# A change to a kernel

A Trainium2 kernel in raw Bass. Each change is traced through the code before it is run; then its result is given, and at the end why.

## The inputs

From the reference program:

~~~python
D_MODEL = 1024
BATCH = 1
SEQ = 256
DEPTH = 2
N_EVEN = (DEPTH + 1) // 2
N_ODD = DEPTH // 2
POOL_WINDOWS = (2, 4, 8, 16)
POOL_GROUPS = 4
POOL_WIDTH = D_MODEL // 2
POOL_GDIM = POOL_WIDTH // POOL_GROUPS
SGU_GROUPS = 4
SGU_WIDTH = D_MODEL // 2
SGU_GDIM = SGU_WIDTH // SGU_GROUPS
SGU_CHUNK = 128
EVEN_IN = POOL_WIDTH + 2 * SGU_WIDTH
EVEN_MIX = POOL_WIDTH + SGU_WIDTH
NSA_HEADS = 8
NSA_KV_GROUPS = 2
NSA_HPG = NSA_HEADS // NSA_KV_GROUPS
NSA_HEAD_DIM = 64
NSA_WIDTH = NSA_HEADS * NSA_HEAD_DIM
NSA_KV_WIDTH = NSA_KV_GROUPS * NSA_HEAD_DIM
CMP_BLOCK = 32
CMP_STRIDE = 16
CMP_HIDDEN = 128
SEL_BLOCK = 64
SEL_TOPK = 16
WINDOW = 512
Q_BLOCK = 128
FORCE_SCORE = 1.0e4
ROPE_THETA = 500000.0
ROPE_DIM = NSA_HEAD_DIM // 4
RET_HEADS = 4
RET_HEAD_DIM = 128
RET_WIDTH = RET_HEADS * RET_HEAD_DIM
RET_CHUNK = 128
RET_THETA = 10000.0
ODD_IN = NSA_WIDTH + 6 * NSA_KV_WIDTH + 3 * NSA_HEADS + 4 * RET_WIDTH
ODD_MIX = NSA_WIDTH + RET_WIDTH
NEG_INF = -1.0e30
N_MOD = 9
def setup_inputs(seed=0):
    out = dict(first_inputs(seed))
    for name, value in second_inputs(seed + 1).items():
        if name != "x":
            out[name + "_2"] = value
    return out
def setup_inputs(seed=0):
    import zlib
    import numpy as np
    out = dict(_drawn_inputs(seed))
    spreads = {}
    factors = {'ev_sgu_ln_g': 2.706,
     'ev_sgu_ln_b': 6.956,
     'od_cmp_k_pos': 8.0,
     'norm_g_2': 4.208,
     'da_subln_2': 8.0,
     'ga_q_norm_2': 8.0,
     'ga_k_norm_2': 8.0}
    for name, (base, spread) in spreads.items():
        noise = np.random.default_rng([zlib.crc32(name.encode()), seed]).standard_normal(out[name].shape)
        drawn = base * np.exp(spread * noise) if base else spread * noise
        out[name] = __import__('jax').numpy.asarray(drawn.astype(out[name].dtype))
    for name, factor in factors.items():
        out[name] = (out[name] * factor).astype(out[name].dtype)
    return out
~~~

## The kernel

This version passes the check below. Parts that the changes do not touch are left out, as marked.

~~~python
from collections import namedtuple
from contextlib import ExitStack
import numpy as np
import concourse.bass as bass
from concourse import mybir
P = 128
D = 1024
KD = D // P
T = 256
T2 = 2 * T
F = 2816
KF = F // P
# ... lines 13 to 32 left out
    for seg, (blocks, size, tiles) in enumerate(SEGMENTS):
# ... lines 34 to 61 left out
VEC_COLS = {}
# ... lines 63 to 68 left out
    VEC_COLS[_name] = (_at, _n)
# ... lines 70 to 81 left out
Mark = namedtuple("Mark", "sem n")
def build(nc, A, out):
    fp32, f32r, i32 = mybir.dt.float32, mybir.dt.float32r, mybir.dt.int32
    ACT, ALU, AX = mybir.ActivationFunctionType, mybir.AluOpType, mybir.AxisListType.X
    MUL, ADD, SUB = ALU.mult, ALU.add, ALU.subtract
    ds = bass.ds
    with ExitStack() as ctx:
        def sb(name, shape, dt=fp32):
            return ctx.enter_context(nc.sbuf_tensor(name, shape, dt))
        H = sb("H", [P, KD, T2])
        HN = [sb("HN_hi", [P, KD, T2], f32r), sb("HN_lo", [P, KD, T2], f32r)]
        Y = sb("Y", [P, KD, T2])
        WHI = [sb(f"whi{s}", [P, BLK], f32r) for s in range(2)]
        with ExitStack() as g:
            RAW = [g.enter_context(nc.sbuf_tensor(f"raw{s}", [P, BLK], fp32)) for s in range(SLOTS)]
        WLO = [sb(f"wlo{s}", [P, BLK], f32r) for s in range(SLOTS)]
        TMP = [sb(f"tmp{s}", [P, T2]) for s in range(2)]
        HALVES = [sb("half0", [P, 2 * T2]), sb("half1", [P, 2 * T2])]
        SQ = [HALVES[1][:, s * T2:(s + 1) * T2] for s in range(2)]
        ACC = sb("acc", [P, T2])
# ... lines 102 to 108 stand in the diff
                 g.enter_context(nc.sbuf_tensor("G_lo", [P, KF, T2], f32r))]
        ARENA = sb("ARENA", [P, 2 * KF * T2])
        BANK = [ctx.enter_context(nc.psum_tensor(f"bank{n}", [P, 512], fp32)) for n in range(8)]
# ... lines 112 to 118 stand in the diff
        block = ctx.enter_context(nc.Block())
        def vec(name, a=0, n=None):
            at, size = VEC_COLS[name]
            return VEC[:, at + a:at + (size if n is None else a + n)]
        ident, ones = vec("ident"), vec("ones")
        def carve():
            at = [0]
# ... lines 126 to 140 left out
        def program(pe=None, act=None, dve=None, pool=None, sp=None):
            count = dict.fromkeys(names, 0)
            NV, NS, NT, NG = nc.vector, nc.scalar, nc.tensor, nc.gpsimd
            def up(name, n=1):
                count[name] += n
                return Mark(sems[name], count[name])
            def now(name):
                return Mark(sems[name], count[name])
# ... lines 149 to 184 left out
                        holds[slot] = ("tile_done", DONE[base + b])
# ... lines 186 to 214 left out
                                sp.wait_ge(sems["tile_done"], lin(DONE, base + b + j - SLOTS, i))
# ... lines 216 to 222 left out
                            holds[(base + b - SLOTS + j) % SLOTS] = ("tile_done", DONE[base + b - SLOTS + j])
# ... lines 224 to 237 left out
                        .then_inc(sems["w_lo"], 1)
            def product(out, n, col, wk, x, k, kx, N, w, xp, start, stop):
                return NT.matmul(out[:, 0:N], (WHI[n % 2], WLO[n % SLOTS])[w][:, k * wk + col:k * wk + col + P],
                                 x[xp][:, kx, 0:N], start=start, stop=stop)
            def three(bank, N, n, x, col, kt, wk, x0=0, start=True, stop=True):
                steps = [(a, b, k) for a, b in ((0, 0), (0, 1), (1, 0)) for k in range(kt)]
# ... lines 244 to 293 stand in the diff
                if act:
                    def body(i, n):
# ... lines 296 to 315 stand in the diff
                dve.wait_ge(sems[f"half_in{h % 2}"], i * 16 * 2 * gemv + 16 * (base + gemv * t + h // 2 + 1))
                if h % 2 == 0:
                    need = base + gemv * t + h // 2 - 1
                    if need > 0:
                        dve.wait_ge(sems["ada_red"], i * 2 * gemv + need)
                for k in range(4):
                    for s in range(2):
                        at = 16 * (base + gemv * t) + 8 * h + 2 * k + s
# ... lines 324 to 331 left out
            def gemv_reduce(i, t, gemv, base):
                for a in range(gemv):
                    b = gemv * t + a
                    pe.wait_ge(sems["ada_sum"], i * 32 * gemv + 16 * (base + b + 1))
                    for m in range(2):
                        for s in range(2):
                            mm = NT.matmul(BANK[7][:, ds(i * 8 * gemv + (4 * b + 2 * m + s), 1)],
                                           (ACC, DIAG)[b % 2][:, s * T + m * P:s * T + (m + 1) * P], ones[:, 0:1],
                                           start=True, stop=True)
                    mm.then_inc(sems["ada_red"], 1)
            def adaln_gain(L, j, which, mods):
                row, n = 3 * j + 1 + which, 2 * j + which
                mod = MOD[:, 72 * L + 8 * row:72 * L + 8 * row + 8, :]
# ... lines 345 to 375 stand in the diff
                    if (GU // 2 - 1) * gemv < planned:
                        gemv_reduce(0, GU // 2 - 1, gemv, base)
# ... lines 378 to 380 left out
                            act.wait_ge(sems["tile_done"], i * 8 + (DONE[n] - 1 + m))
# ... lines 382 to 384 left out
                        act.wait_ge(sems["tile_done"], lin(DONE, n + 1, i))
# ... lines 386 to 401 left out
                            dve.wait_ge(sems["tile_done"], i * 8 + (DONE[n + 1] - 1 + m))
# ... lines 403 to 415 left out
                if planned:
                    blocks = planned
                    up("ada_sum", 16 * blocks)
                    reduced, kept, halves_done = up("ada_red", blocks), up("ada_out"), now("ada_sum")
                    first = 2 * GEMV_AT[seg]
                    if on(dve, reduced):
                        NV.tensor_tensor(MOD[:, first:first + 2 * blocks, :], BANK[7][:, 0:4 * blocks].rearrange("p (a s) -> p a s", s=2),
                                         vec("ada_b")[:, first:first + 2 * blocks].unsqueeze(2).to_broadcast([P, 2 * blocks, 2]), ADD)\
                            .then_inc(kept.sem, 1)
                    for L, j, which in GAINS_AFTER[seg]:
# ... lines 426 to 432 stand in the diff
                    pe.wait_ge(hidden.sem, hidden.n - 2)
                    def body(i, n):
                        m = (n - n1) // 2
                        if m >= 2 or not isinstance(i, int):
                            pe.wait_ge(sems["evac"], i * 2 + (e1 + m - 1))
                        for s in range(2):
                            pe.wait_ge(sems["w_lo"], lin(range(1, NBLK + 1), n + s, i))
                            if m == 0 and s == 1:
# ... lines 441 to 465 stand in the diff
                    return False
                for m in marks:
                    if m is not None:
                        eng.wait_ge(*m)
                return True
            def bcast(ap, *shape):
                return ap.to_broadcast([P, *shape])
            filling = {}
            def fill_begin(seg, bank, *free):
                filling.update(blocks=FILLS[seg], at=0, bank=BANK[bank], free=free)
            def fill(products):
                for _ in range(products):
                    block, tile, k = filling["at"] // 16, filling["at"] // 8, filling["at"] % 8
                    if block >= len(filling["blocks"]):
                        return
                    if pe:
                        slot, loads = ADA_AT[filling["blocks"][block]]
                        if filling["at"] == 0:
                            for m in (*filling["free"], silu_c):
                                if m is not None:
                                    pe.wait_ge(*m)
                        if filling["at"] % 16 == 0:
                            pe.wait_ge(sems[f"w_in{slot}"], 16 * loads)
                        col = k * 2 * P + (tile % 2) * P
                        mm = NT.matmul(filling["bank"][:, 2 * tile:2 * tile + 2], RAW[slot][:, col:col + P], C[:, k, :],
                                       start=k == 0, stop=k == KD - 1)
                        if filling["at"] % 16 == 15:
                            mm.then_inc(sems["ada_used"], 1)
                    filling["at"] += 1
            def fill_end():
                fill(16 * len(filling["blocks"]))
                n = len(filling["blocks"])
                if not n:
                    return None
                done = up("ada_used", n)
                tiles = slice(2 * filling["blocks"][0], 2 * filling["blocks"][0] + 2 * n)
                kept = up("ada_out")
                if on(dve, done):
# ... lines 504 to 606 stand in the diff
                hi = up("hn_hi")
                if on(act, *ready):
                    NS.activation(HN[0][:, k, cols], src, ACT.Copy).then_inc(hi.sem, 1)
                lo = up("hn_lo")
# ... lines 611 to 613 left out
            def rope(tiles, rot, cos, sin, *ready, banks=(4, 5, 6, 7)):
                free = [None] * len(banks)
# ... lines 616 to 632 left out
            def tile_norm(items, gain, factor, ready, eps=vec("eps6"), banks=(5, 6)):
# ... lines 634 to 709 left out
                act.dma_start(VEC[:, :], A["vec"]).then_inc(in_vec.sem, 16)
# ... lines 711 to 716 left out
            C = SMALL[:, 48:64].rearrange("p (k s) -> p k s", s=2)
            if on(act, in_vec):
                NS.activation(SMALL[:, 48:64], vec("c"), ACT.Silu).then_inc(silu_c.sem, 1)
            for n in range(2):
                if act:
# ... lines 722 to 734 stand in the diff
            W1, W2 = piece(T), piece(T)
# ... lines 736 to 742 stand in the diff
                act.dma_start(SGUW, A["sgu_w"]).then_inc(in_tab.sem, 16)
# ... lines 744 to 749 stand in the diff
                NG.affine_select(out=SGUW, in_=SGUW, compare_op=ALU.is_ge, fill=0.0, base=0,
                                 pattern=[[0, 4], [1, P]], channel_multiplier=-1).then_inc(sguw.sem, 1)
            act_uv = up("act_step")
            if on(act, z):
                NS.activation(Z[:, 4:12, :], Z[:, 4:12, :], ACT.Gelu_apprx_tanh).then_inc(act_uv.sem, 1)
            last = z
# ... lines 756 to 821 left out
            for g in range(4):
                mm_done = up("pe_step")
                if on(pe, vt, sguw, mixed):
                    for c in range(2):
                        mm = NT.matmul(BANK[g][:, c * P:(c + 1) * P], VT[:, 2 * g + c, :], SGUW[:, g, :], start=True, stop=True)
                    mm.then_inc(mm_done.sem, 1)
                b1, b2 = up("dve_step"), up("dve_step")
                if on(dve, mm_done):
                    NV.tensor_tensor(DIFF[:, g, :].rearrange("p (c t) -> p c t", c=2), BANK[g][:, 0:T].rearrange("p (c t) -> p c t", c=2),
                                     SGUB[:, g, :].unsqueeze(1).to_broadcast([P, 2, P]), ADD).then_inc(b1.sem, 1)
                    dve.wait_ge(*b1)
# ... lines 833 to 842 stand in the diff
            piece = carve()
            Z = piece(28, T)
# ... lines 845 to 849 left out
            PB = [PBS[:, 2 * b:2 * b + 2] for b in range(3)]
            BLKS = PBS.rearrange("p a q -> p (a q)")[:, 0:32 * 30].rearrange("p (l n) -> p l n", l=32)
            COSN, SINN, COSR, SINR = (piece(T) for _ in range(4))
            HID = piece(4, 15)
            KCT, VC = piece(15), piece(P)
            VTOK = piece(4, P)
            GT = piece(2, 24)
            PC = [piece(15) for _ in range(3)]
            PT = [piece(5, P) for _ in range(2)]
# ... lines 859 to 1085 left out
            for hh in range(2):
# ... lines 1087 to 1091 left out
                if on(dve, tot):
                    NV.scalar_tensor_tensor(o2, BANK[4 + hh][:, :], -1.0 / P, o2, MUL, ADD).then_inc(cen.sem, 1)
            nrm = tile_norm([(RO[:, h, :], T, None) for h in range(4)], lambda h: vec("gn_g", h, 1), None, [cen], vec("eps5"), (5, 6))
            for h in range(4):
                gated = up("dve_step")
# ... lines 1097 to 1107 stand in the diff
                exps, mult, trans, copied, pv, kept = {}, {}, {}, {}, {}, {}
                last = len(unit_list)
                def small(at, u, n=2):
                    return SMALL[:, at + 2 * (u % 3):at + 2 * (u % 3) + n]
                NEGM, MAXM, SUM, CO = 0, 6, 24, 30
                for it in range(last + 3):
# ... lines 1114 to 1171 left out
                    if r >= 0:
# ... lines 1173 to 1175 left out
                        if on(pe, copied[r], kept.get(r - 1)):
                            for c in range(nk // P):
                                mm = NT.matmul(BANK[6][:, 0:P], V(k0 // P + c, v), PT[b][:, c * P:(c + 1) * P],
                                               start=c == 0, stop=c == nk // P - 1)
                            mm.then_inc(o.sem, 1)
                        if on(act, o):
# ... lines 1182 to 1188 stand in the diff
            PB = [piece(2, T2) for _ in range(3)]
            PT = [piece(T2) for _ in range(2)]
            CS = piece(2, T)
# ... lines 1192 to 1228 left out
            if on(dve, le):
                NV.tensor_tensor(LP[:, 4:5], LP[:, 3:4], LP[:, 2:3], SUB).then_inc(l4.sem, 1)
                dve.wait_ge(*l4)
                NV.tensor_scalar(LP[:, 5:6], LP[:, 4:5], -LAMBDA_INIT, None, ADD).then_inc(l5.sem, 1)
            both = (slice(0, 64), slice(64, P))
# ... lines 1234 to 1246 stand in the diff
            PB = [piece(2, T2) for _ in range(3)]
            PT = [piece(T2) for _ in range(2)]
            CS = piece(2, T)
# ... lines 1250 to 1253 left out
            first = here()
# ... lines 1255 to 1264 left out
            units = [(Z[:, 4 + h, :], Z[:, h // 4, :], h // 4, qt * P, 0, full, h) for h in range(8) for qt in range(2)]
            o = attend(units, float(np.float32(P ** -0.5)), lambda c, g: VTK[:, 2 * c + g, :], PB, PT, None, [roped, vt])
            his, los = [], []
# ... lines 1268 to 1276 stand in the diff
                for m in res:
                    sp.wait_ge(*m)
                sp.dma_start(out, H[:, :, 0:T]).then_inc(sems["stored"], 16)
                sp.wait_ge(sems["stored"], 16)
        @block.sync
        def _(eng):
            program(sp=eng)
        @block.gpsimd
        def _(eng):
# ... lines 1286 to 1333 left out
    count = np.stack([1.0 / np.minimum(np.arange(16) + 1, 2 ** (g + 1)) for g in range(4)]).reshape(1, 64)
    inv = 1.0 / f32(500000.0) ** (np.arange(0, 16, 2, dtype=f32) / f32(16))
# ... lines 1336 to 1338 left out
    inv = 1.0 / f32(10000.0) ** (np.arange(0, P, 2, dtype=f32) / f32(P))
# ... lines 1340 to 1344 left out
    I = {k: np.asarray(v) for k, v in inputs.items()}
# ... lines 1346 to 1364 left out
        mix_pre=by_feature(I["ln_mix_pre"]), mix_post=by_feature(I["ln_mix_post"]), ffn_pre=by_feature(I["ln_ffn_pre"]),
        ffn_post=by_feature(I["ln_ffn_post"]), norm_g=by_feature(I["norm_g_2"]), pool_scale=by_feature(I["ev_pool_scale"]),
# ... lines 1367 to 1370 left out
        eps6=np.full((P, 1), 1e-6, f32), eps5=np.full((P, 1), 1e-5, f32), f_nsa=tab["f_nsa"], f_ret=tab["f_ret"],
# ... lines 1372 to 1397 left out
~~~

## The check

Each version is built for the chip and then run in the instruction-level simulator with its race detector on. The run must end, and the outputs must be finite and agree with the reference within bounds. A version can fail by a data race, a semaphore race, a deadlock, NaN or inf, wrong values, a read of memory that it has not written, or a refusal by the build. The simulator fills memory that was never written with NaN and refuses most reads of bytes that still belong to an earlier tile.

## Change 1, to the kernel above

~~~diff
--- before.py
+++ after.py
@@ -102,7 +102,7 @@
         DIAG = sb("diag", [P, T2])
         VEC = sb("VEC", [P, NVEC])
         MOD = sb("MOD", [P, 144, 2])
-        GA = sb("GA", [P, 2, 6, KD, 2])
+        GA = sb("GA", [P, 2 * 6 * KD * 2])
         SMALL = sb("SMALL", [P, 64])
         with ExitStack() as g:
             G = [g.enter_context(nc.sbuf_tensor("G_hi", [P, KF, T2], f32r)),
@@ -112,7 +112,7 @@
         sems = {}
         names = ["w_in0", "w_in1", "w_in2", "w_in3", "half_in0", "half_in1", "gain", "ada_sum", "ada_red", "w_hi", "w_lo", "ada_used", "ada_out", "tile_done",
                  "evac", "gate_read", "up_done", "g_hi", "g_lo", "in_h", "in_ctx", "in_vec", "in_tab", "sq",
-                 "sq_sum", "total", "root", "rstd", "scaled", "hn_hi", "hn_lo", "resid", "act_c",
+                 "sq_sum", "total", "root", "rstd", "scaled", "hn_hi", "hn_lo", "normed", "gg", "gg_sum", "hg", "hg_sum", "resid", "act_c",
                  "pe_step", "act_step", "dve_step", "pool_step", "stored", "rows"]
         for n in names:
             sems[n] = ctx.enter_context(nc.semaphore(n))
@@ -244,50 +244,88 @@
                 for j, (a, b, k) in enumerate(steps):
                     mm = product(bank, n, col, wk, x, k, x0 + k, N, a, b, start and j == 0, stop and j == len(steps) - 1)
                 return mm
-            def first_pair(banks, N, n, ready):
-                for m in range(2):
-                    for k in range(KD):
-                        if m == 0:
-                            pe.wait_ge(*ready[0][k])
-                        for w in range(2):
-                            product(banks[m], n, m * P, 2 * P, HN, k, k, N, w, 0, k == 0 and w == 0, False)
-                for m in range(2):
-                    for k in range(KD):
-                        if m == 0:
-                            pe.wait_ge(*ready[1][k])
-                        mm = product(banks[m], n, m * P, 2 * P, HN, k, k, N, 0, 1, False, k == KD - 1)
-                    mm.then_inc(sems["tile_done"], 1)
+            def first_blocks(N, n, ready, after):
+                LAG = 3
+                for j in range(KD + LAG):
+                    for m in range(2):
+                        if j < KD:
+                            if m == 0:
+                                pe.wait_ge(*ready[0][j])
+                            for w in range(2):
+                                product(BANK[m], n, m * P, 2 * P, HN, j, j, N, w, 0, j == 0 and w == 0, False)
+                    for m in range(2):
+                        if 1 <= j <= KD:
+                            if m == 0:
+                                pe.wait_ge(*ready[1][j - 1])
+                            mm = product(BANK[m], n, m * P, 2 * P, HN, j - 1, j - 1, N, 0, 1, False, j == KD)
+                            if j == KD:
+                                mm.then_inc(sems["tile_done"], 1)
+                    if j == LAG:
+                        pe.wait_ge(sems["w_lo"], n + 2)
+                        if after is not None:
+                            pe.wait_ge(*after)
+                    for m in range(2):
+                        for w, xp in ((0, 0), (1, 0), (0, 1)) if j >= LAG else ():
+                            k = j - LAG
+                            mm = product(BANK[2 + m], n + 1, m * P, 2 * P, HN, k, k, N, w, xp, k == 0 and (w, xp) == (0, 0),
+                                         k == KD - 1 and xp == 1)
+                        if j == KD + LAG - 1:
+                            mm.then_inc(sems["tile_done"], 1)
+            YY, GG, HG = ACC, HALVES[0][:, 0:T2], HALVES[0][:, T2:2 * T2]
             def clear_sum(N):
                 z = up("dve_step")
                 if on(dve, held_acc[0]):
-                    NV.memset(ACC[:, 0:N], 0.0).then_inc(z.sem, 1)
+                    NV.memset(YY[:, 0:N], 0.0)
+                    NV.memset(HALVES[0][:, :], 0.0).then_inc(z.sem, 1)
                 return z
-            def add_square(i, s0, step, index, buf, N):
+            def add_square(i, s0, step, index, k, buf, N):
+                first = isinstance(i, int) and not index
                 dve.wait_ge(sems["sq"], i * step + (s0[0] + index + 1))
-                if index or not isinstance(i, int):
+                if not first:
                     dve.wait_ge(sems["sq_sum"], i * step + (s0[1] + index))
-                NV.tensor_tensor(ACC[:, 0:N], ACC[:, 0:N], SQ[buf][:, 0:N], ADD).then_inc(sems["sq_sum"], 1)
-            def put_out(i, s0, step, index, dst, bank, buf, N, squares):
-                if squares:
-                    if index >= 2 or not isinstance(i, int):
-                        act.wait_ge(sems["sq_sum"], i * step + (s0[1] + index - 1))
-                    NS.activation(SQ[buf][:, 0:N], bank[:, 0:N], ACT.Square).then_inc(sems["sq"], 1)
-                NS.activation(dst, bank[:, 0:N], ACT.Copy).then_inc(sems["evac"], 1)
+                NV.tensor_tensor(YY[:, 0:N], YY[:, 0:N], SQ[buf][:, 0:N], ADD).then_inc(sems["sq_sum"], 1)
+                dve.wait_ge(sems["evac"], i * step + (s0[2] + index + 1))
+                if not first:
+                    dve.wait_ge(sems["hg_sum"], i * step + (s0[1] + index))
+                NV.tensor_tensor(TMP[0][:, 0:N], H[:, k, 0:N], Y[:, k, 0:N], MUL).then_inc(sems["hg"], 1)
+                dve.wait_ge(sems["gg"], i * step + (s0[1] + index + 1))
+                NV.tensor_tensor(GG[:, 0:N], GG[:, 0:N], DIAG[:, 0:N], ADD).then_inc(sems["gg_sum"], 1)
+                dve.wait_ge(sems["hg"], i * step + (s0[1] + index + 1))
+                NV.tensor_tensor(HG[:, 0:N], HG[:, 0:N], TMP[0][:, 0:N], ADD).then_inc(sems["hg_sum"], 1)
+            def put_out(i, s0, step, index, dst, bank, buf, N, gains, k=None):
+                if gains is None:
+                    NS.activation(dst, bank[:, 0:N], ACT.Copy).then_inc(sems["evac"], 1)
+                    return
+                first = isinstance(i, int) and not index
+                if index >= 2 or not isinstance(i, int):
+                    act.wait_ge(sems["sq_sum"], i * step + (s0[1] + index - 1))
+                NS.activation(SQ[buf][:, 0:N], bank[:, 0:N], ACT.Square).then_inc(sems["sq"], 1)
+                if not first:
+                    act.wait_ge(sems["gg_sum"], i * step + (s0[1] + index))
+                for c, n, gain, _ in gains:
+                    op = NS.activation(DIAG[:, c:c + n], bank[:, c:c + n], ACT.Square, scale=gain(k))
+                op.then_inc(sems["gg"], 1)
+                for c, n, gain, _ in gains:
+                    op = NS.activation(Y[:, k if isinstance(k, int) else ds(k, 1), c:c + n], bank[:, c:c + n], ACT.Copy, scale=gain(k))
+                op.then_inc(sems["evac"], 1)
             def here():
                 return split[0], count["evac"]
-            def linear(blocks, N, dst, ready=(None,), squares=False, after=None, base=None):
-                (n0, e0), s0 = base or here(), (count["sq"], count["sq_sum"])
+            def linear(blocks, N, dst, ready=(None,), gains=None, after=None, base=None):
+                (n0, e0), s0 = base or here(), (count["sq"], count["sq_sum"], count["evac"])
+                squares = gains is not None
                 zero = clear_sum(N) if squares else None
                 def at(i, n, per=2):
                     return 2 * (n - n0)
-                if on(pe, after):
+                if on(pe, None if ready[0] else after):
                     def body(i, n):
+                        if n == n0 + 1 and isinstance(i, int) and ready[0] is not None:
+                            return
                         pe.wait_ge(sems["w_lo"], lin(range(1, NBLK + 1), n, i))
                         banks = [BANK[2 * ((n - n0) % 2) + m] for m in range(2)]
                         if n - n0 >= 2:
                             pe.wait_ge(sems["evac"], i * 8 + (e0 + at(i, n) - 2))
                         if n == n0 and isinstance(i, int) and ready[0] is not None:
-                            return first_pair(banks, N, n, ready)
+                            return first_blocks(N, n, ready, after)
                         for m in range(2):
                             three(banks[m], N, n, HN, m * P, KD, 2 * P).then_inc(sems["tile_done"], 1)
                     run(pe, blocks, 1, body, head=0 if base else 2)
@@ -296,20 +334,19 @@
                         for m in range(2):
                             t = at(i, n) + m
                             act.wait_ge(sems["tile_done"], i * 8 + (DONE[n] - 1 + m))
-                            put_out(i, s0, 8, t, dst[:, ds(i * 8 + t, 1), 0:N], BANK[2 * ((n - n0) % 2) + m], m, N, squares)
+                            put_out(i, s0, 8, t, dst[:, ds(i * 8 + t, 1), 0:N], BANK[2 * ((n - n0) % 2) + m], m, N, gains, t)
                         split_hi(i, n + 2)
                     run(act, blocks, 1, body, head=0 if base else 2)
                 if on(dve, zero):
                     def body(i, n):
                         if squares:
                             for m in range(2):
-                                add_square(i, s0, 8, at(i, n) + m, m, N)
+                                add_square(i, s0, 8, at(i, n) + m, at(i, n) + m, m, N)
                         split_lo(i, n + 2)
                     run(dve, blocks, 1, body, head=0 if base else 2)
                 split[0] += blocks
-                if squares:
-                    up("sq", 2 * blocks)
-                    up("sq_sum", 2 * blocks)
+                for x in SUMS if squares else ():
+                    up(x, 2 * blocks)
                 return up("evac", 2 * blocks)
             def gemv_half(i, t, h, gemv, base):
                 acc, dst = (t * gemv + h // 2) % 2, (ACC, DIAG)
@@ -345,31 +382,29 @@
                 g = vec("norm_g", (6 * L + n) * KD, KD).unsqueeze(2).to_broadcast([P, KD, 2])
                 done = up("gain")
                 if on(dve, mods):
-                    NV.scalar_tensor_tensor(GA[:, L, 3 * which + j], mod, (0.5, 1.0, 0.5)[j] if which else 1.0, g,
+                    NV.scalar_tensor_tensor(GA[:, (6 * L + 3 * which + j) * KD * 2:][:, 0:KD * 2].rearrange("p (k s) -> p k s", s=2), mod, (0.5, 1.0, 0.5)[j] if which else 1.0, g,
                                             MUL if which else ADD, MUL).then_inc(done.sem, 1)
                 return done
-            def ffn(N, ready, after=None, seg=None):
+            SUMS = ("sq", "sq_sum", "gg", "gg_sum", "hg", "hg_sum")
+            def ffn(N, gains, ready, after=None, seg=None):
                 gemv, planned = PER_PAIR, GEMV.get(seg, 0)
                 n0 = split[0]
                 g0, u0, h0, l0 = (count[x] for x in ("gate_read", "up_done", "g_hi", "g_lo"))
                 base = count["ada_red"]
                 if planned and sp:
-                    sp.wait_ge(*now("total"))
+                    sp.wait_ge(*now("hn_hi"))
                     next(loader, None)
                 if pe:
                     def body(i, n):
+                        if n == n0:
+                            pe.wait_ge(sems["w_lo"], n + 1)
+                            return first_blocks(N, n, ready, after)
                         for s in range(2):
                             if s == 0 and n > n0 and (n - n0 - 2) // 2 * gemv < planned:
                                 gemv_reduce(i, (n - n0) // 2 - 1, gemv, base)
                             pe.wait_ge(sems["w_lo"], lin(range(1, NBLK + 1), n + s, i))
                             if n > n0:
                                 pe.wait_ge(sems["up_done" if s else "gate_read"], i * 4 + ((u0 if s else g0) + n - n0))
-                            elif s:
-                                if after is not None:
-                                    pe.wait_ge(*after)
-                            if n == n0 and s == 0:
-                                first_pair(BANK[0:2], N, n, ready)
-                                continue
                             for m in range(2):
                                 three(BANK[2 * s + m], N, n + s, HN, m * P, KD, 2 * P).then_inc(sems["tile_done"], 1)
                     run(pe, GU, 2, body, head=1)
@@ -426,7 +461,7 @@
                         kept = adaln_gain(L, j, which, kept)
                     if act:
                         act.wait_ge(*halves_done)
-                n1, e1, s0 = split[0], count["evac"], (count["sq"], count["sq_sum"])
+                n1, e1, s0 = split[0], count["evac"], (count["sq"], count["sq_sum"], count["evac"])
                 zero = clear_sum(N)
                 if pe:
                     pe.wait_ge(*now("gate_read"))
@@ -441,25 +476,26 @@
                                 pe.wait_ge(*hidden)
                             three(BANK[m % 2], N, n + s, G, 0, HALF, P, s * HALF, s == 0, s == 1).then_inc(sems["tile_done"], 1)
                     run(pe, DOWN, 2, body, head=1)
-                if act:
+                if on(act, hidden):
                     NS.activation(SMALL[:, 47:48], vec("eps6"), ACT.Sqrt)
                     def body(i, n):
                         m = (n - n1) // 2
                         act.wait_ge(sems["tile_done"], lin(DONE, n, i))
                         split_hi(i, n + 2)
                         act.wait_ge(sems["tile_done"], lin(DONE, n + 1, i))
-                        put_out(i, s0, 2, m, Y[:, ds(i * 2 + m, 1), 0:N], BANK[m % 2], m % 2, N, True)
+                        put_out(i, s0, 2, m, None, BANK[m % 2], m % 2, N, gains, m if isinstance(i, int) else i * 2 + m)
                         split_hi(i, n + 3)
                     run(act, DOWN, 2, body, head=1)
                 if on(dve, zero):
                     def body(i, n):
                         split_lo(i, n + 2)
-                        add_square(i, s0, 2, (n - n1) // 2, (n - n1) // 2 % 2, N)
+                        m = (n - n1) // 2
+                        add_square(i, s0, 2, m, m if isinstance(i, int) else ds(i * 2 + m, 1), m % 2, N)
                         split_lo(i, n + 3)
                     run(dve, DOWN, 2, body, head=1)
                 split[0] += DOWN
-                up("sq", KD)
-                up("sq_sum", KD)
+                for x in SUMS:
+                    up(x, KD)
                 return up("evac", KD)
             def on(eng, *marks):
                 if eng is None:
@@ -504,103 +540,146 @@
                     NV.tensor_tensor(MOD[:, tiles, :], filling["bank"][:, 0:4 * n].rearrange("p (a s) -> p a s", s=2),
                                      vec("ada_b")[:, tiles].unsqueeze(2).to_broadcast([P, 2 * n, 2]), ADD).then_inc(kept.sem, 1)
                 return kept
-            def inverse_root(N, total, sums, out_bank, at, fills):
+            def inverse_root(N, total, sums, at, *ready):
                 c = N // P
-                root = up("root")
-                if on(act, total):
-                    NS.activation(SMALL[:, at:at + c], sums[:, 0:c], ACT.Sqrt, bias=vec("eps6"), scale=1.0 / D).then_inc(root.sem, 1)
-                inv = up("rstd")
+                root, inv = up("root"), up("rstd")
+                if on(act, total, *ready):
+                    NS.activation(SMALL[:, at:at + c], sums, ACT.Sqrt, bias=vec("eps6"), scale=1.0 / D).then_inc(root.sem, 1)
                 if on(dve, root):
                     NV.reciprocal(SMALL[:, at:at + c], SMALL[:, at:at + c]).then_inc(inv.sem, 1)
-                diag = up("dve_step")
+                return inv
+            def spread_out(N, at, buf, out_bank, inv):
+                diag, spread = up("dve_step"), up("pe_step")
                 if on(dve, inv):
-                    for j in range(c):
-                        op = NV.tensor_scalar(DIAG[:, j * P:(j + 1) * P], ident, SMALL[:, at + j:at + j + 1], None, MUL)
+                    for j in range(N // P):
+                        op = NV.tensor_scalar(buf[:, j * P:(j + 1) * P], ident, SMALL[:, at + j:at + j + 1], None, MUL)
                     op.then_inc(diag.sem, 1)
-                fill(fills)
-                spread = up("pe_step")
                 if on(pe, diag):
-                    NT.matmul(out_bank[:, 0:N], ones, DIAG[:, 0:N], start=True, stop=True).then_inc(spread.sem, 1)
+                    NT.matmul(out_bank[:, 0:N], ones, buf[:, 0:N], start=True, stop=True).then_inc(spread.sem, 1)
                 return spread
+            RMS_Y, RMS_H, T1, T2C, HH = 32, 36, 24, 28, 40
+            def add_up(buf, N, bank, at, *ready):
+                total = up("total")
+                if on(pe, *ready):
+                    for c in range(N // P):
+                        mm = NT.matmul(bank[:, at + c:at + c + 1], buf[:, c * P:(c + 1) * P], ones[:, 0:1], start=True, stop=True)
+                    mm.then_inc(total.sem, 1)
+                return total
+            def square_sum(c0, N, *ready):
+                s0, t0 = count["sq"], count["total"]
+                free = now("sq_sum")
+                if on(act, *ready):
+                    for k in range(KD):
+                        if k >= 2:
+                            act.wait_ge(sems["total"], t0 + k - 1)
+                        NS.activation(SQ[k % 2][:, 0:N], H[:, k, c0:c0 + N], ACT.Square).then_inc(sems["sq"], 1)
+                if pe:
+                    for k in range(KD):
+                        pe.wait_ge(sems["sq"], s0 + k + 1)
+                        for c in range(N // P):
+                            mm = NT.matmul(BANK[4][:, c:c + 1], SQ[k % 2][:, c * P:(c + 1) * P], ones[:, 0:1],
+                                           start=k == 0 and c == 0, stop=k == KD - 1, skip_group_check=True)
+                        mm.then_inc(sems["total"], 1)
+                up("sq", KD)
+                total, kept = up("total", KD), up("dve_step")
+                if on(dve, total):
+                    NV.tensor_copy(SMALL[:, HH + c0 // P:HH + (c0 + N) // P], BANK[4][:, 0:N // P]).then_inc(kept.sem, 1)
+                return kept
             def norms(N, post, n_pre, pre, ready, seg):
-                fill_begin(seg, 3, *ready) if seg is not None else filling.update(blocks=[], at=0)
+                fill_begin(seg, 7, *ready) if seg is not None else filling.update(blocks=[], at=0)
+                if pe and count["ada_out"]:
+                    pe.wait_ge(*now("ada_out"))
                 if dve and count["gain"]:
                     dve.wait_ge(*now("gain"))
-                resid = None
+                known = ready[-1]
                 if post:
-                    total = up("total")
-                    if on(pe, now("sq_sum"), *ready):
-                        for c in range(N // P):
-                            mm = NT.matmul(BANK[6][:, c:c + 1], ACC[:, c * P:(c + 1) * P], ones[:, 0:1], start=True, stop=True)
-                        mm.then_inc(total.sem, 1)
+                    c = N // P
+                    total = add_up(YY, N, BANK[6], 0, now("sq_sum"), *ready)
                     held_acc[0] = total
-                    rs = inverse_root(N, total, BANK[6], BANK[7], 32, 8)
-                    fill(16)
-                    c0, r0 = count["scaled"], count["resid"]
-                    if on(dve, rs, *ready):
+                    inv = inverse_root(N, total, BANK[6][:, 0:c], RMS_Y, *ready)
+                    if pre:
+                        add_up(GG, N, BANK[4], 0, now("gg_sum"))
+                        total = add_up(HG, N, BANK[4], 4, now("hg_sum"))
+                        held_acc[0] = total
+                    rs_y = spread_out(N, RMS_Y, DIAG, BANK[7], inv)
+                    if pre:
+                        a1, a2, a3, a4, a5 = (up("dve_step") for _ in range(5))
+                        rms, hh = SMALL[:, RMS_Y:RMS_Y + c], SMALL[:, HH:HH + c]
+                        t1, t2 = SMALL[:, T1:T1 + c], SMALL[:, T2C:T2C + c]
+                        if on(dve, total):
+                            NV.tensor_tensor(t1, BANK[4][:, 4:4 + c], rms, MUL).then_inc(a1.sem, 1)
+                            NV.tensor_tensor(t2, BANK[4][:, 0:c], rms, MUL).then_inc(a2.sem, 1)
+                            dve.wait_ge(*a1)
+                            NV.scalar_tensor_tensor(hh, t1, 2.0, hh, MUL, ADD).then_inc(a3.sem, 1)
+                            dve.wait_ge(*a2)
+                            NV.tensor_tensor(t2, t2, rms, MUL).then_inc(a4.sem, 1)
+                            dve.wait_ge(*a4)
+                            NV.tensor_tensor(hh, hh, t2, ADD).then_inc(a5.sem, 1)
+                        known = a5
+                if not pre:
+                    last = up("resid", KD)
+                    c0, r0 = count["scaled"], last.n - KD
+                    if on(dve, rs_y, *ready):
                         for k in range(KD + 1):
                             if k < KD:
                                 if k >= 2:
                                     dve.wait_ge(sems["resid"], r0 + k - 1)
-                                for c, n, gain, shift in post:
-                                    op = NV.scalar_tensor_tensor(TMP[k % 2][:, c:c + n], Y[:, k, c:c + n], gain(k), BANK[7][:, c:c + n], MUL, MUL)
-                                op.then_inc(sems["scaled"], 1)
+                                NV.tensor_tensor(TMP[k % 2][:, 0:N], Y[:, k, 0:N], BANK[7][:, 0:N], MUL).then_inc(sems["scaled"], 1)
                             if k:
                                 dve.wait_ge(sems["scaled"], c0 + k)
                                 NV.tensor_tensor(H[:, k - 1, 0:N], H[:, k - 1, 0:N], TMP[(k - 1) % 2][:, 0:N], ADD)\
                                     .then_inc(sems["resid"], 1)
                     up("scaled", KD)
-                    resid = Mark(sems["resid"], r0)
-                    up("resid", KD)
-                if not pre:
-                    return [now("resid")]
-                squares, sums = count["sq"], count["total"]
-                if on(act, *ready):
-                    for k in range(KD):
-                        if post:
-                            act.wait_ge(resid.sem, resid.n + k + 1)
-                        if k >= 2:
-                            act.wait_ge(sems["total"], sums + k - 1)
-                        NS.activation(SQ[k % 2][:, 0:n_pre], H[:, k, 0:n_pre], ACT.Square).then_inc(sems["sq"], 1)
-                for k in range(KD):
-                    if pe:
-                        pe.wait_ge(sems["sq"], squares + k + 1)
-                        for c in range(n_pre // P):
-                            mm = NT.matmul(BANK[4][:, c:c + 1], SQ[k % 2][:, c * P:(c + 1) * P], ones[:, 0:1],
-                                           start=k == 0 and c == 0, stop=k == KD - 1, skip_group_check=True)
-                        mm.then_inc(sems["total"], 1)
-                up("sq", KD)
-                total = up("total", KD)
-                rs = inverse_root(n_pre, total, BANK[4], BANK[5], 36, 8)
-                c0, h0, l0 = count["scaled"], count["hn_hi"], count["hn_lo"]
-                if on(dve, rs, *ready):
-                    for k in range(KD):
-                        for c, n, gain, shift in pre:
-                            op = NV.scalar_tensor_tensor(Y[:, k, c:c + n], H[:, k, c:c + n], gain(k), BANK[5][:, c:c + n], MUL, MUL)
-                        op.then_inc(sems["scaled"], 1)
+                    return [last]
+                inv = inverse_root(n_pre, known, SMALL[:, HH:HH + n_pre // P], RMS_H)
+                rs_h = spread_out(n_pre, RMS_H, SQ[1], BANK[5], inv)
+                kept = fill_end()
+                c0, r0, n0, h0, l0 = (count[x] for x in ("scaled", "resid", "normed", "hn_hi", "hn_lo"))
+                if on(dve, *ready):
+                    if post:
+                        dve.wait_ge(*rs_y)
+                    for j in range(KD + 4):
+                        if post and j < KD:
+                            if j >= 2:
+                                dve.wait_ge(sems["resid"], r0 + j - 1)
+                            NV.tensor_tensor(TMP[j % 2][:, 0:N], Y[:, j, 0:N], BANK[7][:, 0:N], MUL).then_inc(sems["scaled"], 1)
+                        k = j - 1
+                        if post and 0 <= k < KD:
+                            dve.wait_ge(sems["scaled"], c0 + k + 1)
+                            NV.tensor_tensor(H[:, k, 0:N], H[:, k, 0:N], TMP[k % 2][:, 0:N], ADD).then_inc(sems["resid"], 1)
+                        k = j - 2
+                        if 0 <= k < KD:
+                            if k == 0:
+                                dve.wait_ge(*rs_h)
+                            if post:
+                                dve.wait_ge(sems["resid"], r0 + k + 1)
+                            for c, n, gain, shift in pre:
+                                op = NV.scalar_tensor_tensor(Y[:, k, c:c + n], H[:, k, c:c + n], gain(k), BANK[5][:, c:c + n], MUL, MUL)
+                            op.then_inc(sems["normed"], 1)
+                        k = j - 4
+                        if k >= 0:
+                            dve.wait_ge(sems["hn_hi"], h0 + k + 1)
+                            for c, n, gain, shift in pre:
+                                t, hi = Y[:, k, c:c + n], HN[0][:, k, c:c + n].bitcast(fp32)
+                                if shift is None:
+                                    op = NV.tensor_tensor(HN[1][:, k, c:c + n], t, hi, SUB)
+                                else:
+                                    op = NV.scalar_tensor_tensor(HN[1][:, k, c:c + n], t, shift(k), hi, ADD, SUB)
+                            op.then_inc(sems["hn_lo"], 1)
                 if act:
                     for k in range(KD):
-                        act.wait_ge(sems["scaled"], c0 + k + 1)
+                        act.wait_ge(sems["normed"], n0 + k + 1)
                         for c, n, gain, shift in pre:
                             if shift is None:
                                 op = NS.activation(HN[0][:, k, c:c + n], Y[:, k, c:c + n], ACT.Copy)
                             else:
                                 op = NS.activation(HN[0][:, k, c:c + n], Y[:, k, c:c + n], ACT.Identity, bias=shift(k))
                         op.then_inc(sems["hn_hi"], 1)
-                kept = fill_end()
-                if dve:
-                    for k in range(KD):
-                        dve.wait_ge(sems["hn_hi"], h0 + k + 1)
-                        for c, n, gain, shift in pre:
-                            t, hi = Y[:, k, c:c + n], HN[0][:, k, c:c + n].bitcast(fp32)
-                            if shift is None:
-                                op = NV.tensor_tensor(HN[1][:, k, c:c + n], t, hi, SUB)
-                            else:
-                                op = NV.scalar_tensor_tensor(HN[1][:, k, c:c + n], t, shift(k), hi, ADD, SUB)
-                        op.then_inc(sems["hn_lo"], 1)
-                up("scaled", KD)
-                up("hn_hi", KD)
-                up("hn_lo", KD)
+                if post:
+                    up("scaled", KD)
+                    up("resid", KD)
+                for x in ("normed", "hn_hi", "hn_lo"):
+                    up(x, KD)
                 return [[Mark(sems["hn_hi"], h0 + k + 1) for k in range(KD)],
                         [Mark(sems["hn_lo"], l0 + k + 1) for k in range(KD)], kept]
             def keep_split(src, k, cols, *ready):
@@ -722,13 +801,15 @@
                     split_hi(0, n)
                 if dve:
                     split_lo(0, n)
+            def column(ap, first, step, k):
+                return ap[:, first + step * k:first + step * k + 1] if isinstance(k, int) else ap[:, ds(k * step + first, 1)]
             def gain1(name, layer):
-                return [(0, T, lambda k: vec(name, layer * KD + k, 1), None)]
+                return [(0, T, lambda k: column(VEC, VEC_COLS[name][0] + layer * KD, 1, k), None)]
             def pre(L, j, seqs=2):
-                return [(T * s, T, lambda k, s=s: GA[:, L, j, k, s:s + 1], lambda k, s=s: MOD[:, 72 * L + 24 * j + k, s:s + 1])
+                return [(T * s, T, lambda k, s=s: column(GA, ((L * 6 + j) * KD) * 2 + s, 2, k), lambda k, s=s: MOD[:, 72 * L + 24 * j + k, s:s + 1])
                         for s in range(seqs)]
             def post(L, j, seqs=2):
-                return [(T * s, T, lambda k, s=s: GA[:, L, 3 + j, k, s:s + 1], None) for s in range(seqs)]
+                return [(T * s, T, lambda k, s=s: column(GA, ((L * 6 + 3 + j) * KD) * 2 + s, 2, k), None) for s in range(seqs)]
             piece = carve()
             Z = piece(12, T)
             DIFF = piece(4, T)
@@ -736,7 +817,8 @@
             POOLW, SGUW, SGUB = piece(4, P), piece(4, P), piece(4, P)
             COUNT = piece(4, 16)
             VT = piece(8, P)
-            x = norms(T, None, T, gain1("mix_pre", 0), [in_h, in_vec], 0)
+            hh = square_sum(0, T, in_h, in_vec)
+            x = norms(T, None, T, gain1("mix_pre", 0), [hh], 0)
             in_tab = up("in_tab", 64)
             if act:
                 act.dma_start(POOLW, A["pool_w"]).then_inc(in_tab.sem, 16)
@@ -744,6 +826,7 @@
                 act.dma_start(SGUB, A["sgu_b"]).then_inc(in_tab.sem, 16)
                 act.dma_start(COUNT, A["tab_count"].rearrange("p (a b) -> p a b", a=4)).then_inc(in_tab.sem, 16)
             z = linear(6, T, Z, x, after=x[2])
+            square_sum(T, T, in_ctx, z)
             fill_begin(1, 6, z)
             sguw = up("pool_step")
             if on(pool, in_tab):
@@ -833,10 +916,10 @@
                     NV.tensor_tensor(DIFF[:, g, :], DIFF[:, g, :], Z[:, 4 + g, :], MUL).then_inc(b2.sem, 1)
                 mixed = keep_split(DIFF[:, g, :], 4 + g, slice(0, T), b2)
                 fill(16)
-            kept = fill_end()
-            y = linear(4, T, Y, [None], squares=True, after=mixed)
+            adaln_gain(0, 0, 0, fill_end())
+            y = linear(4, T, Y, [None], gain1("mix_post", 0), after=mixed)
             x = norms(T, gain1("mix_post", 0), T, gain1("ffn_pre", 0), [y], 2)
-            y = ffn(T, x, x[2])
+            y = ffn(T, gain1("ffn_post", 0), x, x[2])
             x = norms(T, gain1("ffn_post", 0), T, gain1("mix_pre", 1), [y], 4)
             if STOP == "L0":
                 return finish(sp, [now("resid")])
@@ -1097,11 +1180,10 @@
                 if on(dve, nrm, sg):
                     NV.tensor_tensor(RO[:, h, :], RO[:, h, :], Z[:, 22 + h, :], MUL).then_inc(gated.sem, 1)
                 mixed = keep_split(RO[:, h, :], 4 + h, slice(0, T), gated)
-            y = linear(4, T, Y, [None], squares=True, after=mixed)
+            y = linear(4, T, Y, [None], gain1("mix_post", 1), after=mixed)
             x = norms(T, gain1("mix_post", 1), T, gain1("ffn_pre", 1), [y], 6)
-            gains = adaln_gain(0, 0, 0, x[2])
-            y = ffn(T, x, x[2])
-            x = norms(T, gain1("ffn_post", 1), T2, pre(0, 0), [y, gains, in_ctx], 8)
+            y = ffn(T, gain1("ffn_post", 1), x, x[2])
+            x = norms(T, gain1("ffn_post", 1), T2, pre(0, 0), [y], 8)
             if STOP == "L1":
                 return finish(sp, [now("resid")])
             def attend(unit_list, scale, V, PB, PT, neg_lam, ready, fills=0):
@@ -1182,7 +1264,7 @@
                             NS.activation(Y[:, dest, q0:q0 + P], BANK[6][:, 0:P], ACT.Copy).then_inc(ke.sem, 1)
                         pv[r], kept[r] = o, ke
                 return ke
-            y = ffn(T2, x, x[2], 8)
+            y = ffn(T2, post(0, 0), x, x[2], 8)
             piece = carve()
             Z = piece(24, T2)
             VTK = piece(32, P)
@@ -1234,13 +1316,13 @@
             units = [(Z[:, h, :], Z[:, 8 + h, :], h, qt * P, 0 if qt < 2 else T, both, h) for h in range(8) for qt in range(4)]
             o = attend(units, 0.125, lambda c, h: VTK[:, 16 * (h // 4) + 4 * c + h % 4, :], PB, PT, LP[:, 5:6], [roped, vt, l5])
             x = tile_norm([(Y[:, h, :], T2, h) for h in range(8)], lambda h: vec("subln"), 1.0 - LAMBDA_INIT, [o])
-            y = linear(4, T2, Y, x, squares=True)
+            y = linear(4, T2, Y, x, post(0, 1))
             x = norms(T2, post(0, 1), T2, pre(0, 2), [y], 12)
-            y = ffn(T2, x, x[2], 12)
+            y = ffn(T2, post(0, 2), x, x[2], 12)
             x = norms(T2, post(0, 2), T2, pre(1, 0), [y], 14)
             if STOP == "L2":
                 return finish(sp, [now("resid")])
-            y = ffn(T2, x, None, 14)
+            y = ffn(T2, post(1, 0), x, None, 14)
             piece = carve()
             Z = piece(12, T2)
             VTK = piece(8, P)
@@ -1268,9 +1350,9 @@
             for h in range(8):
                 los.append(keep_split(Y[:, h, 0:T], h, slice(0, T), o))
                 his.append(now("hn_hi"))
-            y = linear(4, T, Y, [his, los], squares=True)
+            y = linear(4, T, Y, [his, los], post(1, 1, 1))
             x = norms(T, post(1, 1, 1), T, pre(1, 2, 1), [y], 18)
-            y = ffn(T, x)
+            y = ffn(T, post(1, 2, 1), x)
             finish(sp, norms(T, post(1, 2, 1), None, None, [y], None))
         def finish(sp, res):
             if sp:
~~~

### Trace

**Step 1, the hunks.**
- GA: [P,2,6,KD,2] becomes flat [P,192].
- names: adds normed, gg, gg_sum, hg, hg_sum.
- first_pair becomes first_blocks, using banks 0-3 with LAG 3. YY=ACC, and GG/HG are the halves of HALVES[0]. clear_sum, add_square and put_out gain TMP[0], DIAG and gain columns.
- linear: gains replaces squares.
- adaln_gain: flat GA write.
- ffn: takes gains; SP waits hn_hi.
- Down phase: put_out and add_square with k; ACT waits `hidden`.
- norms: sum of squares by formula in SMALL 24-43; banks 4, 5, 6, 7; fill bank 3 becomes 7.
- column(), pre, post: flat indexing.
- Head: square_sum for both halves; adaln_gain(0,0,0) moves to the end of fill 1.
- Calls: gains passed to linear and ffn.

**Step 2, GA indexing.** The write begins at (6L+3·which+j)·16, viewed as (k s) with s=2. The read for post(L,j) begins at ((6L+3+j)·8)·2+s and steps by 2. For L=0, j=0, which=1 the write covers 48..63. The read at k=0, s=0 is 48, and at k=7, s=1 it is 63. For L=1, j=2, which=1 it covers 176..191, inside 192. The layouts agree.

**Step 3, the formula.** put_out leaves Y = g·y, GG sums (g·y)² and HG sums h·g·y, while YY sums y². With r = 1/rms, the new sum is hh + 2r·HG + r²·GG. The DVE lines form t1 = HG·r, hh += 2·t1, t2 = GG·r·r, hh += t2. a3 is not awaited by name, but a4's wait has a larger count on the same dve_step, so a3 precedes the last addition. The residual then adds Y·BANK[7], whose gain is already inside Y. The algebra holds.

**Step 4, first_blocks.** The trips are j = 0..10. At j=0, banks 0 and 1 take k=0, high part. At j=1 they take k=1 high and k=0 low. At j=3, `w_lo >= n+2` admits the next block into banks 2 and 3 with k=0. At j=8 the low term of k=7 closes banks 0 and 1, two increments. At j=10, k=7 closes banks 2 and 3, two more. At j=3 ready[1][2] has been awaited, which covers low k=0; at j=10, k=7 was awaited at j=8. Total 4 tile_done, in the old order.

**Step 5, handshakes in the sums.** At index 0, ACT writes SQ[0], DIAG and Y[0], raising sq, gg and evac. DVE waits for sq and evac, forms TMP[0] = H·Y, then waits for gg and hg. At index 1, ACT waits gg_sum >= 1 before overwriting DIAG, and DVE waits hg_sum >= 1 before TMP[0]. At index 7 these become gg_sum >= 7 and hg_sum >= 7. DIAG, SQ and TMP are guarded between the two engines.

**Step 6, DIAG at index 0 after a gemv.** DIAG is also a gemv accumulator read by PE in gemv_reduce. Could ACT overwrite it too early? ACT waits halves_done for DVE's writes. The first down tile_done is issued by PE after its last gemv_reduce, and the Trainium skill (TensorE) says matmuls complete in program order. DIAG is safe.

**Step 7, HALVES.** SP now waits now("hn_hi"). Every hn_hi follows rs_h, whose matmul reads SQ[1], and every earlier PE sum over GG and HG. The new loads cannot overtake those readers. clear_sum waits for held_acc, which is the HG total, before clearing.

**Step 8, the gain columns on ACT.** Formerly `gain(k)` for the post norm was read by DVE inside norms, on the engine that writes GA. Now ACT reads it: `scale=gain(k)`. Who orders ACT behind `NV.scalar_tensor_tensor(GA...).then_inc(done.sem, 1)`? The printed waits on gain are only `dve.wait_ge(*now("gain"))`.

Take `ffn(T2, post(0, 0), x, x[2], 8)`. The printed calls of adaln_gain are (0,0,0), after fill 1, and the loop `for L, j, which in GAINS_AFTER[seg]`. Column group (0,0,which=1) is needed by this very ffn, and before the change was needed by the norm after it. The table itself is left out. Of the printed calls, only this loop at seg 8 can produce it in time.

**Step 9, following the order there.** DVE runs: wait `reduced`, write MOD with kept, wait kept, write GA with gain, then clear_sum. ACT runs: `act.wait_ge(*halves_done)`, which is ada_sum and precedes `reduced`; then `on(act, hidden)`; then tile_done for n1; split_hi(n1+2); tile_done for n1+1; then put_out at index 0.

Does a tile_done carry a DVE mark later than the gain? PE's block n1 waits for gate_read, hidden.n-2 and w_lo for n1; block n1+1 waits for w_lo and `hidden`. The down body on DVE begins with split_lo(n1+2), so w_lo for n1 and n1+1 came from the earlier phase, before the gains. `hidden` was taken before the `if planned` block. `reduced` flows from PE to DVE, not back.

In put_out with index 0 and integer i, `index >= 2` and `not first` are both false, so neither sq_sum nor gg_sum is awaited. Both `NS.activation(DIAG..., scale=gain(0))` and `NS.activation(Y[...], scale=gain(0))` read GA[:, 48:50] while nothing places the DVE write before them. From index 1, gg_sum >= 1 is later than the gain on DVE, so only index 0 is open. In time the gain may well land first, since PE has two blocks of matmuls, but no semaphore says so.

**Step 10, the fill bank.** norms now fills BANK[7], and with post set, `rs_y` is also in BANK[7]. PE issues `kept = fill_end()` after both spreads and waits only for ready and silu_c, while DVE reads BANK[7][:, 0:N] eight times. If FILLS for seg 2, 4 or 6 is not empty, this is an overwrite. FILLS is left out, so this stays conditional. If those fills do hold blocks 4-7, the moved adaln_gain would also read MOD too early.

**Step 11, square_sum(T,T).** Its BANK[4] copy returns a mark that is dropped. The next writers of BANK[4] lie in left-out lines, so this remains open. SMALL 40-43 clears attend's ranges, 0..11 and 24..35; tile_norm's columns are not printed.

**Step 12, weighing.** The arithmetic and counts hold. The firmest fault is the ACT read of GA at index 0 of ffn 8's down phase, unordered against DVE's gain write. BANK[7] is a second possible fault, an overwrite, met earlier if its fills exist. The GA read points to a report from the race detector; the forecast is a data race.

Verdict before the run: it fails with a data race (chance of passing: 14 in 100).

### Result

The version failed with a data race.

~~~text
RaceCondition: Single-core race (core 0)
READ(GA) without proper synchronization with prior op WRITE(GA) which is DVE instruction #1301, but this READ is only synchronized with DVE instructions through #1299.
Prior Instruction I-6810 : DVE TensorScalarPtr wait:S[ada_out]>=3 out=[dt.float32@GA_set+48:[[192, 128], [1, 16]]] in=[dt.float32@MOD_set+32:[[288, 128], [1, 16]], 0.5, dt.float32@VEC_set+72:[[985, 128], [1, 8], [0, 2]]] op0=AluOpType.mult reverse0=False op1=AluOpType.mult reverse1=False apply_transpose=False is_tensor_scalar_addr=False is_scalar_tensor_tensor=True is_tensor_tensor_scan=False negate_second_output=False  update:S[gain]++1
Current Instruction I-2557 : ACT Activation out=[dt.float32@diag_set:[[512, 128], [1, 256]]] in=[dt.float32@bank0_set:[[512, 128], [1, 256]], 0, dt.float32@GA_set+48:[[192, 128], [1, 1]], 0] func=ActivationFunctionType.Square 
~~~

## Trying a fix

Steps 8 and 9 found this. DVE #1301 is the gain write of `GA+48`; ACT's Square into `diag` reads it while synchronized only through #1299. A repair must place ACT behind `gain` before the down phase; one wait there covers every gain made inside `ffn`, whichever segment.

~~~diff
--- before.py
+++ after.py
@@ -477,5 +477,5 @@
                             three(BANK[m % 2], N, n + s, G, 0, HALF, P, s * HALF, s == 0, s == 1).then_inc(sems["tile_done"], 1)
                     run(pe, DOWN, 2, body, head=1)
-                if on(act, hidden):
+                if on(act, hidden, now("gain")):
                     NS.activation(SMALL[:, 47:48], vec("eps6"), ACT.Sqrt)
                     def body(i, n):
~~~

The wait counts all gains written so far, so both index 0 reads of GA follow them. `adaln_gain(0, 0, 0)` precedes the first `ffn`, so the count is never zero. No cycle appears: the gains need only `reduced` and MOD, neither of which needs ACT's down phase. Later gains come from DVE in order, so the count is safe. Remaining risks are faults further on, in left-out users of SMALL or BANK[4], that this race hid. A pass is more likely than not. Chance of passing: 72 in 100.

The patched version passed the check.

The pass confirms that the wait of `act` on `gain` closes the GA race and that no further fault stops the check, though the patched version was not run on a chip. The patch cures the fault. It gives up the overlap of ScalarE's down phase with gain writes that the phase does not read, such as any `which=0` gains in the table `GAINS_AFTER`, which is left out. The gains for `linear` made inside `ffn` are covered by the same wait.

## Why change 1 failed

The deciding rule is that engines run independently and are ordered only through semaphores, which the Trainium skill's page on the architecture states. Before the change VectorE both wrote and read the gain, and the read stood behind `dve.wait_ge(*now("gain"))`. The change moved the read to ScalarE, in `put_out`, and gave that engine no wait that follows the write at index 0. A chip has the same unordered pair, so a stale gain is possible there (not run).

The trace in hindsight. Steps 8 and 9 decided it, with the right pair, column and index. One detail of step 8 is too narrow: the printed waits on `gain` also include `on(dve, mods)`, since the loop passes each gain mark to the next `adaln_gain`. That wait is on DVE too, so the conclusion stands. Step 9's placing of `hidden` before `if planned`, and step 8's attribution of the gain to seg 8, rested on left-out lines; the message bears out the second. Step 10's BANK[7] doubt and step 11's BANK[4] doubt concern lines that the patched version keeps, and the check found no fault in either. FILLS for those segments likely holds nothing harmful, but the table is not printed. Step 10's "waits only for ready and silu_c" is also too narrow: `fill` waits for `w_in` of its slot, and `norms` has PE wait for `ada_out` before the spreads. Neither printed wait names DVE's later reads of BANK[7], so the doubt was reasonable.

To carry over. When a scale or gain read moves from the engine that writes it to another engine, look for a wait on the write's own semaphore, or on a mark that is ordered after the write (as `gg_sum` is from index 1), at the first trip, where `index` guards skip the loop's waits.
